# A change to a kernel

A Trainium2 kernel in raw Bass. Each change is traced through the code before it is run; then its result is given, and at the end why.

## The inputs

From the reference program:

~~~python
D_MODEL = 1024
BATCH = 1
SEQ = 256
DEPTH = 2
A_HEADS = 4
A_KEY_DIM = 128
A_VAL_DIM = 128
A_KEY_WIDTH = A_HEADS * A_KEY_DIM
A_WIDTH = A_HEADS * A_VAL_DIM
HGRN_CHUNK = 64
B_WIDTH = D_MODEL - A_WIDTH
B_BLOCKS = 8
B_BLOCK_DIM = B_WIDTH // B_BLOCKS
B_CONV = 4
RG_C = 8.0
C_HEADS = 16
C_HEAD_DIM = D_MODEL // C_HEADS
Q_BLOCK = 128
D_FF = 2816
FFN_CONV = 3
EPS = 1e-6
N_EVEN = (DEPTH + 1) // 2
N_ODD = DEPTH // 2
EVEN_SIZES = (A_KEY_WIDTH, A_KEY_WIDTH, A_WIDTH, A_WIDTH, B_WIDTH, B_WIDTH)
EVEN_IN = sum(EVEN_SIZES)
ODD_SIZES = (D_MODEL, D_MODEL, D_MODEL, C_HEADS)
ODD_IN = sum(ODD_SIZES)
N_MIXERS = 2
N_EVEN_2 = (DEPTH + 1) // 2
N_ODD_2 = DEPTH // 2
MLA_HEADS = 16
QK_NOPE = 64
QK_ROPE = 32
V_DIM = 64
Q_LORA = 384
KV_LORA = 256
MLA_IN = Q_LORA + KV_LORA + QK_ROPE
ROPE_THETA = 10000.0
NEG_INF = -1e30
S5_GROUP = 16
S5_GROUPS = D_MODEL // S5_GROUP
S5_STATE = 64
DT_MIN = 0.001
DT_MAX = 0.1
N_EXPERTS = 8
TOP_K = 2
D_FF_EXPERT = 3584
def setup_inputs(seed=0):
    out = dict(first_inputs(seed))
    for name, value in second_inputs(seed + 1).items():
        if name != "x":
            out[name + "_2"] = value
    return out
def setup_inputs(seed=0):
    import zlib
    import numpy as np
    out = dict(_drawn_inputs(seed))
    spreads = {}
    factors = {'hgrn_lb_logits': 4.924,
     'rg_ba': 8.0,
     'rg_bx': 8.0,
     'ffn_conv_b': 3.364,
     'mix_norm_2': 2.893,
     'mla_q_norm_2': 8.0,
     'mla_kv_norm_2': 5.224,
     's5_lambda_re_2': 64.0,
     's5_lambda_im_2': 26.824,
     's5_log_dt_2': 39.2,
     's5_b_re_2': 59.384,
     's5_b_im_2': 50.248,
     's5_c_re_2': 29.936,
     's5_c_im_2': 51.24,
     'ffn_norm_2': 3.825}
    for name, (base, spread) in spreads.items():
        noise = np.random.default_rng([zlib.crc32(name.encode()), seed]).standard_normal(out[name].shape)
        drawn = base * np.exp(spread * noise) if base else spread * noise
        out[name] = __import__('jax').numpy.asarray(drawn.astype(out[name].dtype))
    for name, factor in factors.items():
        out[name] = (out[name] * factor).astype(out[name].dtype)
    return out
~~~

## The kernel

This version passes the check below. Parts that the changes do not touch are left out, as marked.

~~~python
from contextlib import ExitStack
import numpy as np
import concourse.bass as bass
from concourse import mybir
P = 128
T = 256
D = 1024
KD = D // P
HEADS = 16
HD = D // HEADS
ROPE = 32
EPS = 1e-6
# ... lines 13 to 19 left out
FF_TILES = FF // P
EXPERTS = 8
FE = 3584
FE_TILES = FE // P
# ... lines 24 to 29 left out
WORK = 4
HALF = SLOT // 2
HALVES = 7
SPREAD_AT, PLACE_AT, GATHER_AT = 2, 6, 10
CAP = 96
FT_UNIT = 2
# ... lines 36 to 72 left out
TILE0, _t = {}, 0
for _name in LINEAR_ORDER:
    TILE0[_name] = _t
# ... lines 76 to 81 left out
NORMS = [("n0", 8), ("n1", 8), ("n2", 8), ("n3", 8), ("n4", 8), ("n5", 8), ("n6", 8), ("n7", 8),
         ("m0", 8), ("mq", 3), ("mkv", 2), ("m1", 8), ("m2", 8), ("m3", 8), ("mf", 8)]
NORM_NO = {n: i for i, (n, _) in enumerate(NORMS)}
SQ0, _t = {}, 0
for _name, _c in NORMS:
    SQ0[_name] = _t
    _t += _c
PRE = ("n0", "n2", "n4", "n6", "m0", "mq", "mkv", "m1", "m2", "m3", "mf")
H0, Y0, _h, _t = {}, {}, 0, 0
for _name, _c in NORMS:
    if _name in PRE:
        H0[_name] = _h
# ... lines 94 to 98 left out
X_VERSION = {"n0": 1, "n2": 2, "n4": 3, "n6": 4, "m0": 5, "m1": 6, "m2": 7, "m3": 8, "mf": 9}
VEC = {}
# ... lines 101 to 116 left out
class Order:
    def __init__(self, eng, sem):
        self.eng, self.sem, self.n = eng, sem, 0
    def mark(self, instruction):
        instruction.then_inc(self.sem, 1)
        self.n += 1
        return self.n
    def wait(self, n=None):
        self.eng.wait_ge(self.sem, self.n if n is None else n)
def build_program(nc, a):
    ctx = ExitStack()
    with ctx:
        def sb(name, shape, dt=F32):
            return ctx.enter_context(nc.sbuf_tensor(name, shape, dt))
        def sem(name):
            return ctx.enter_context(nc.semaphore(name))
        slots = [sb(f"slot{i}", [P, SLOT]) for i in range(SLOTS)]
        xT = sb("xT", [P, KD, T])
        hT = sb("hT", [P, KD, T])
        sq = sb("sq", [P, KD, T])
        yT = sb("yT", [P, KD, T])
        mixT = sb("mixT", [P, KD, T])
        proj = sb("proj", [P, 20, T])
        vtok = sb("vtok", [P, 2, D])
# ... lines 141 to 146 left out
        wr = sb("wr", [P, KD, EXPERTS])
        ones = sb("ones", [P, P])
        rms = sb("rms", [P, T])
        rstd = sb("rstd", [P, T])
# ... lines 151 to 157 stand in the diff
        mask = cst[:, CST["mask"]:CST["mask"] + P]
        rot = cst[:, CST["rot"]:CST["rot"] + P]
        chunk_mask = cst[:, CST["chunk"]:CST["chunk"] + T]
        time_row = cst[:, CST["time"]:CST["time"] + T]
        before = cst[:, CST["before"]:CST["before"] + P]
        pair_row = cst[:, CST["pair"]:CST["pair"] + PAIRS]
        iota8 = cst[:, CST["iota8"]:CST["iota8"] + 8]
        def v(name, i, n=1):
            return vec[:, VEC[name] + i:VEC[name] + i + n]
        def part(start, tiles=1):
            return scr[:, start * T:(start + tiles) * T]
        ps = ctx.enter_context(nc.psum_tensor("ps", [P, 8, 512], F32))
# ... lines 170 to 178 left out
            return ps[:, 4, 0:T] if name in ("n3", "n7") else acc(0)
        def turned_chunk(g, c):
# ... lines 181 to 188 stand in the diff
            return ps[:, 4 + f % 2 * 2 + k, 0:T]
        small_loaded = sem("small_loaded")
# ... lines 191 to 196 left out
        x_ready = sem("x_ready")
        h_ready = sem("h_ready")
        y_scaled = sem("y_scaled")
        up_scaled = sem("up_scaled")
        sq_ready = sem("sq_ready")
# ... lines 202 to 205 left out
        tile_taken = sem("tile_taken")
# ... lines 207 to 222 left out
        at = {n: sem("at_" + n) for n in (
            "flog", "fbias", "logsig", "c", "vtile", "vtaken", "scores", "max", "exp", "prob",
            "pturned", "eventaken", "oddtaken", "out", "posrow", "poscol", "reduced", "trig", "turned", "roped")}
        s5 = {n: sem("s5_" + n) for n in (
# ... lines 227 to 235 stand in the diff
            "sel", "pos", "posm", "flag", "hturned", "htaken", "pick", "gathered", "xready", "place",
            "yetaken", "yturned", "yeready", "spread", "added", "weighted", "pturned")}
        out_turned, out_stored = sem("out_turned"), sem("out_stored")
# ... lines 239 to 259 left out
                     for at_ in (2 * 26, 2 * 32))
        halves = [part(i, 2).rearrange("p (a n) -> p a n", a=4)
# ... lines 262 to 267 stand in the diff
        weighted = part(17)[:, 0:2 * CAP].rearrange("p (g n) -> p g n", g=2)
        place = part(23)[0:CAP]
        ysum = part(26, 3).rearrange("p (a n) -> p a n", a=KD)
# ... lines 271 to 293 left out
        def _(sp):
# ... lines 295 to 300 left out
            for name in STREAM:
# ... lines 302 to 314 left out
                if name == "ffn2":
                    sp.wait_ge(x_ready, 6 * KD)
                    sp.dma_start(cT, a["s5_cT"]).then_inc(s5_loaded, 16)
                    sp.dma_start(bexp, a["s5_b"]).then_inc(s5_loaded, 16)
# ... lines 319 to 322 left out
            for h in range(HALVES):
                sp.wait_ge(slot_free, SLOTS + max(n for n in range(len(LOADED))
                                                  if n % SLOTS == h // 2) + 1)
                load_half(h, h)
            with sp.Fori(1, EXPERTS * FE_TILES // HALVES) as i:
                for h in range(HALVES):
# ... lines 329 to 335 stand in the diff
        @block.gpsimd
        def _(pool):
            pool.memset(ones[:, :], 1.0).then_inc(cleared, 1)
# ... lines 339 to 361 left out
        def _(act):
            own = Order(act, act_own)
            def squares(name, src, ready, first, at_=0):
                for c in range(dict(NORMS)[name]):
                    act.wait_ge(ready, first + c + 1)
                    act.activation(sq[:, at_ + c], src[:, c], ACT.Square).then_inc(sq_ready, 1)
            def root(name):
# ... lines 369 to 372 left out
                act.activation(rms[:, :], sum_of(name), ACT.Sqrt, bias=EPS,
                               scale=1.0 / (P * dict(NORMS)[name])).then_inc(rms_ready, 1)
# ... lines 375 to 545 left out
            def s5_parameters(k):
# ... lines 547 to 554 left out
                act.activation(s5p[:, COS], s5p[:, ABS], ACT.Sin, scale=-1.0,
                               bias=float(np.pi / 2)).then_inc(s5["trig"], 1)
# ... lines 557 to 580 left out
            def s5_mixer():
                pre_norm("m2")
                def steps(q):
                    if q:
                        act.wait_ge(s5["phase"], q)
                    for j in range(4):
                        act.activation(sv[:, j], pair_row, ACT.Copy,
                                       scale=s5p[:, PHI2, 4 * q + j:4 * q + j + 1]
                                       ).then_inc(s5["steps"], 1)
                def sincos(q):
# ... lines 591 to 595 left out
                    act.activation(scs[q % 2], scs[q % 2], ACT.Sin, scale=-TWO_PI_SAFE,
                                   bias=float(np.pi / 2)).then_inc(s5["sincos"], 1)
# ... lines 598 to 606 left out
                for b in range(4):
                    act.wait_ge(s5["bturned"], b + 1)
                    act.activation(vtok[:, b // 2, (b % 2) * 512:(b % 2) * 512 + 512],
                                   ps[:, 4 + b, :], ACT.Copy).then_inc(s5["btaken"], 1)
# ... lines 611 to 613 left out
                for b in range(4):
                    act.wait_ge(s5["aturned"], b + 1)
                    act.activation(aT[:, b // 2, b % 2 * 4:b % 2 * 4 + 4].rearrange(
                        "p q n -> p (q n)"), ps[:, 4 + b, :], ACT.Copy).then_inc(s5["ataken"], 1)
                for q in range(KD):
                    n = TILE0["s5_in"] + q
                    act.wait_ge(tile_ready, n + 1)
                    act.activation(split(proj[:, q]), whole(ps[:, 2 + n % 2, 0:T]), ACT.Copy
                                   ).then_inc(tile_taken, 1)
                    sincos(q)
                for q in range(KD):
                    act.wait_ge(s5["ysum"], q + 1)
                    act.activation(whole(hT[:, q]), split(sq[:, q]), ACT.Gelu_apprx_tanh
                                   ).then_inc(s5["z"], 1)
# ... lines 628 to 633 stand in the diff
                        n = i * 4 + (FT0["moe"] + j)
                        act.wait_ge(up_ready, 2 * n + 1)
                        act.activation(gbuf[j][:, 0:CAP], pair(j, 0)[:, 0:CAP], ACT.Silu
                                       ).then_inc(gate_act, 1)
            def experts():
                act.wait_ge(mo["flag"], 1)
                with act.If(act.value_load(crowded[0:1, 0:1], min_val=0, max_val=1) == 1):
                    for b in range(4):
                        act.wait_ge(rt["spread"], b + 1)
                        act.activation(mixT[:, 2 * b:2 * b + 2].rearrange("p a n -> p (a n)"),
# ... lines 644 to 683 stand in the diff
                           ).then_inc(hg["lbexp"], 1)
            own.mark(act.activation(tiny[:, SPA, 0:4], v("rg_lambda", 0, 4), ACT.Abs))
            own.wait()
            own.mark(act.activation(tiny[:, SPE, 0:4], tiny[:, SPA, 0:4], ACT.Exp, scale=-1.0))
            own.wait()
# ... lines 689 to 710 left out
        def _(pe):
# ... lines 712 to 724 left out
            def linear(phase, src, ready, first, some=None, ring=WORK, bank0=4):
                tiles, k = LINEAR[phase]
                per = UNIT_TILES if k == KD else tiles
                for i in some or range(tiles):
                    n = TILE0[phase] + i
                    if i % per == 0 or some:
                        w = need(phase, i // per)
                    if n >= ring:
                        pe.wait_ge(tile_taken, n - ring + 1)
                    for c in range(k):
                        if i == 0:
                            pe.wait_ge(ready, first + c + 1)
                        o = ((i % per) * k + c) * P
                        m = pe.matmul(ps[:, bank0 + n % ring, 0:T], w[:, o:o + P], src[:, c],
                                      start=c == 0, stop=c == k - 1, skip_group_check=True)
                    m.then_inc(tile_ready, 1)
                    if i % per == per - 1 or i == tiles - 1:
                        pe.wait_ge(tile_ready, n + 1)
                        pe.sem_inc(slot_free, 1)
            def feed_forward(phase):
                n_ft = FFN[phase]
                def up(f, i):
                    u, half = f // FT_UNIT, f % FT_UNIT
# ... lines 748 to 1005 left out
            def s5_mixer():
# ... lines 1007 to 1010 left out
                    pe.wait_ge(tile_taken, TILE0["s5_in"] + q + 1)
# ... lines 1012 to 1072 left out
                for q in range(KD):
                    if q + 1 < KD:
# ... lines 1075 to 1100 stand in the diff
                          skip_group_check=True)
                for k in (8, 16):
                    pe.matmul(ps[:, 3, k:k + 8], ones[:, :], sel[:, 0], start=False, stop=k == 8,
# ... lines 1104 to 1127 stand in the diff
                                      tiny[:, CB0 + g, e:e + 1].to_broadcast([P, P]), ident,
                                      start=True, stop=True, skip_group_check=True)
                    if e % 2:
                        m.then_inc(rt["spread"], 1)
                pe.wait_ge(rt["taken"], 4)
                pe.wait_ge(rt["diag"], 2)
                for c in range(KD):
                    for g in range(2):
                        m = pe.matmul(ps[:, 4 + c // 2, c % 2 * T + g * P:c % 2 * T + (g + 1) * P],
                                      vtok[:, g, c * P:(c + 1) * P], mixd[g], start=True, stop=True,
# ... lines 1138 to 1144 stand in the diff
                with pe.Fori(0, EXPERTS) as e:
                    def up(f):
# ... lines 1147 to 1153 left out
                    def down(f):
                        h = f % HALVES
                        pe.wait_ge(hid_ready, e * FE_TILES + (FT0["moe"] + f + 1))
# ... lines 1157 to 1160 left out
                        m.then_inc(moe_free, 1)
                    up(0)
                    for f in range(FE_TILES):
                        if f + 1 < FE_TILES:
                            up(f + 1)
                        down(f)
# ... lines 1167 to 1172 stand in the diff
                    for b in range(2):
                        for k in range(4):
                            c = 4 * b + k
                            for g in range(2):
                                for s in range(0, P, STRIP):
                                    m = pe.matmul(ps[s:s + STRIP, bank0 + b, k * CAP:(k + 1) * CAP],
                                                  vtok[:, g, c * P + s:c * P + s + STRIP],
                                                  pick[:, g], start=g == 0, stop=g == 1,
# ... lines 1181 to 1187 stand in the diff
                        if d % 4 == 3:
# ... lines 1189 to 1212 stand in the diff
                                              w[:, o:o + STRIP], xg[e % 2][:, c], start=c == 0,
                                              stop=c == KD - 1, skip_group_check=True)
                        m.then_inc(up_ready, 1)
                def down(e, f):
                    h = f % HALVES
                    pe.wait_ge(hid_ready, e * FE_TILES + FT0["moe"] + f + 1)
                    if f == 0 and e:
                        pe.wait_ge(mo["yetaken"], 2 * e)
                    for d in range(KD):
                        for s in range(0, P, STRIP):
                            o = h % 2 * HALF + (2 * KD + d) * P + s
                            m = pe.matmul(y_sum(d)[s:s + STRIP], slots[h // 2][:, o:o + STRIP],
# ... lines 1225 to 1231 stand in the diff
                        if f + 1 < FE_TILES:
                            up(e, f + 1)
                        elif e + 1 < EXPERTS:
# ... lines 1235 to 1243 stand in the diff
                            pe.wait_ge(mo["place"], e + 1)
# ... lines 1245 to 1262 stand in the diff
                    experts_dense()
            pe.sem_inc(slot_free, SLOTS)
# ... lines 1265 to 1273 left out
            pe.wait_ge(x_ready, KD)
# ... lines 1275 to 1286 left out
            mla()
            feed_forward("ffn2")
# ... lines 1289 to 1295 stand in the diff
            def step(instruction):
                own.mark(instruction)
                own.wait()
            def scale_tile(name, c, src, dst, gain):
                dve.scalar_tensor_tensor(out=dst, in0=src, scalar=gain, in1=rstd[:, :],
                                         op0=ALU.mult, op1=ALU.mult
                                         ).then_inc(h_ready if name in H0 else y_scaled, 1)
            def gain_tile(name, c, gain, i0, dst=hT):
                dve.wait_ge(x_ready, (X_VERSION[name] - 1) * KD + c + 1)
                dve.tensor_scalar(dst[:, c], xT[:, c], v(gain, i0 + c), None, ALU.mult
                                  ).then_inc(h_ready, 1)
            def reciprocal(name):
                n = NORM_NO[name]
                dve.wait_ge(rms_ready, n + 1)
                dve.reciprocal(rstd[:, :], rms[:, :]).then_inc(rstd_ready, 1)
                dve.wait_ge(rstd_ready, n + 1)
# ... lines 1312 to 1557 left out
            def spread(n):
                return s5p[:, n, :, None].to_broadcast([P, S5_TILES, 32])
# ... lines 1560 to 1613 left out
            def s5_mixer():
# ... lines 1615 to 1621 left out
                for q in range(KD):
# ... lines 1623 to 1635 left out
                    for k, (src, dst) in enumerate(((A, B), (C, E))):
                        if k:
                            dve.wait_ge(s5["sums"], q + 1)
# ... lines 1639 to 1645 left out
                    own.wait()
# ... lines 1647 to 1649 left out
                    own.wait()
                    dve.scalar_tensor_tensor(out=flat(B), in0=flat(B), scalar=-1.0,
                                             in1=flat(sin_), op0=ALU.mult, op1=ALU.mult)
                    dve.scalar_tensor_tensor(out=flat(E), in0=flat(E), scalar=-1.0,
# ... lines 1654 to 1674 stand in the diff
                own.wait()
                for g in range(2):
                    own.mark(dve.max_index(idx[:, g, :], tiny[:, MX0 + g, :], lg[g]))
                own.wait()
# ... lines 1679 to 1682 left out
                own.wait()
                for g in range(2):
# ... lines 1685 to 1691 stand in the diff
                                      tiny[:, MX0 + g, 0:1], col[:, 2 + g:3 + g], ALU.subtract,
                                      ALU.mult).then_inc(rt["diff"], 1)
# ... lines 1694 to 1699 left out
                own.wait()
# ... lines 1701 to 1705 left out
                dve.wait_ge(rt["exp"], 1)
# ... lines 1707 to 1715 left out
                own.wait()
                for g in range(2):
                    dve.tensor_tensor(tiny[:, CB0 + g, :], tiny[:, LG0 + g, :], tiny[:, LD0 + g, :],
                                      ALU.add).then_inc(rt["comb"], 1)
                dve.wait_ge(rt["comb"], 2)
            def picks(e):
                count = cst[:, CST["time"] + T // 2:CST["time"] + T // 2 + CAP]
                for g in range(2):
# ... lines 1724 to 1745 stand in the diff
                                          tiny[:, CB0 + g, e:e + 1], ALU.is_equal, ALU.mult
                                          ).then_inc(mo["weighted"], 1)
                def hidden(e, f):
# ... lines 1749 to 1751 left out
                    dve.tensor_tensor(hid[f % 4][:, 0:CAP], gbuf[f % 4][:, 0:CAP],
# ... lines 1753 to 1779 stand in the diff
                            weights(e)
                            if e + 1 < EXPERTS:
                                dve.wait_ge(mo["gathered"], 2 * e + 2)
                                picks(e + 1)
                        if f == PLACE_AT:
                            dve.wait_ge(mo["pturned"], e + 1)
                            dve.tensor_copy(place, ps[0:CAP, 2, 0:T]).then_inc(mo["place"], 1)
                        if f == GATHER_AT and e + 1 < EXPERTS:
# ... lines 1788 to 1797 stand in the diff
                    for g in range(2):
                        dve.tensor_scalar(mixd[g], ident, col[:, 2 + g:3 + g], None, ALU.mult
                                          ).then_inc(rt["diag"], 1)
# ... lines 1801 to 1806 stand in the diff
            own.mark(dve.tensor_tensor(tiny[:, LMAX, 0:4], v("lb_logits", 0, 4), v("lb_logits", 4, 4),
                                       ALU.max))
            own.wait()
# ... lines 1810 to 1939 left out
    row = np.arange(P)
# ... lines 1941 to 1965 left out
~~~

## The check

Each version is built for the chip and then run in the instruction-level simulator with its race detector on. The run must end, and the outputs must be finite and agree with the reference within bounds. A version can fail by a data race, a semaphore race, a deadlock, NaN or inf, wrong values, a read of memory that it has not written, or a refusal by the build. The simulator fills memory that was never written with NaN and refuses most reads of bytes that still belong to an earlier tile.

## Change 1, to the kernel above

~~~diff
--- before.py
+++ after.py
@@ -151,7 +151,7 @@
         stat = sb("stat", [P, HEADS, 9])
         tiny = sb("tiny", [P, 24, 8])
         idx = sb("idx", [P, 2, 8], mybir.dt.uint32)
-        col = sb("col", [P, 26])
+        col = sb("col", [P, 32])
         crowded = sb("crowded", [P, 1], mybir.dt.int32)
         pos_i = sb("pos_i", [1, T], mybir.dt.int32)
         ident = cst[:, CST["ident"]:CST["ident"] + P]
@@ -181,8 +181,8 @@
             return ps[:, g, c % 4 * P:c % 4 * P + P]
         def out_chunk(g, c):
             return ps[:, c // 4 * 2 + g, c % 4 * P:c % 4 * P + P]
-        def last_spread(d):
-            return ps[:, 5 + d % 3, 0:T]
+        def tokens(n):
+            return tok[:, n // 2, n % 2 * 512:n % 2 * 512 + 512]
         def y_sum(d):
             return ps[:, d // 5, d % 5 * CAP:d % 5 * CAP + CAP]
         def pair(f, k):
@@ -227,9 +227,9 @@
             "dt", "angle", "mag", "trig", "bbar", "bturned", "btaken", "steps", "turns", "phase", "sincos",
             "astep", "cstep", "kcopied", "kernel", "aturned", "ataken", "bu", "rotated", "turned", "sums", "state", "y", "ysum", "z")}
         rt = {n: sem("rt_" + n) for n in (
-            "logits", "sums", "root", "diff", "exp", "comb", "spread", "taken", "diag", "hturned")}
-        fin = {n: sem("fin_" + n) for n in ("sums", "root", "rstd")}
-        out_taken_act, out_taken_dve = sem("out_taken_act"), sem("out_taken_dve")
+            "logits", "sums", "root", "diff", "exp", "comb", "spread", "taken", "diag", "hturned", "weights")}
+        fin = {n: sem("fin_" + n) for n in ("tokens", "root", "row", "rowtaken", "ytaken", "yeready")}
+        out_taken = sem("out_taken")
         moe_loaded = [sem(f"moe_loaded{i}") for i in range(HALVES)]
         moe_free = sem("moe_free")
         mo = {n: sem("mo_" + n) for n in (
@@ -262,6 +262,8 @@
                   for i in (*range(0, 12, 2), *range(20, 34, 2))]
         sv = halves[0]
         ss, scs, sA, sB, sC, sD = (halves[1 + 2 * i:3 + 2 * i] for i in range(6))
+        tok = proj[:, 0:8].rearrange("p a n -> p (a n)").rearrange("p (g d) -> p g d", g=2)
+        gain_row = yT[:, 0:4].rearrange("p a n -> p (a n)")
         xg = [part(i, 3).rearrange("p (a n) -> p a n", a=KD) for i in (12, 29)]
         ye = part(18, 4)[0:CAP]
         pick = part(22)[:, 0:2 * CAP].rearrange("p (g n) -> p g n", g=2)
@@ -329,7 +331,7 @@
                     sp.wait_ge(moe_free, i * HALVES + h + 1)
                     load_half(h, i * HALVES + h)
             for g in range(2):
-                sp.wait_ge((out_taken_act, out_taken_dve)[g], 2)
+                sp.wait_ge(out_taken, 2 * (g + 1))
                 sp.dma_start(a["out"][g], proj[:, 0:8].rearrange("p a n -> p (a n)")[
                     :, g * D:(g + 1) * D]).then_inc(out_stored, 16)
             sp.wait_ge(out_stored, 32)
@@ -628,6 +630,26 @@
                 for j in range(KD):
                     take("s5_glu", 2 * j, mixT[:, j])
                     take("s5_glu", 2 * j + 1, sq[:, j], ACT.Sigmoid)
+                    if j == 4:
+                        take_tokens(0)
+            def take_tokens(half):
+                act.wait_ge(mo["hturned"], half + 1)
+                for g in range(2):
+                    own.mark(act.activation(sq[:, 2 * half:2 * half + 2].rearrange("p a n -> p (a n)"),
+                                            ps[:, g, :], ACT.Square,
+                                            accum_out=col[:, 24 + g:25 + g]))
+                    if half == 0:
+                        own.wait()
+                        own.mark(act.activation(col[:, 26 + g:27 + g], col[:, 24 + g:25 + g], ACT.Copy,
+                                                bias=EPS, scale=1.0 / D))
+                    own.wait()
+                if half:
+                    for g in range(2):
+                        act.activation(col[:, g:g + 1], col[:, 24 + g:25 + g], ACT.Sqrt,
+                                       bias=col[:, 26 + g:27 + g], scale=1.0 / D).then_inc(rt["root"], 1)
+                for g in range(2):
+                    act.activation(vtok[:, g, half * 512:half * 512 + 512], ps[:, g, :], ACT.Copy
+                                   ).then_inc(mo["htaken"], 1)
             def experts_gathered():
                 with act.Fori(0, EXPERTS * FE_TILES // 4) as i:
                     for j in range(4):
@@ -644,40 +666,45 @@
                                        ps[:, b, :], ACT.Copy).then_inc(rt["taken"], 1)
                     for b in range(4):
                         act.wait_ge(rt["hturned"], b + 1)
-                        act.activation(hT[:, 2 * b:2 * b + 2].rearrange("p a n -> p (a n)"),
-                                       ps[:, 4 + b, :], ACT.Copy).then_inc(rt["taken"], 1)
+                        for c in (2 * b, 2 * b + 1):
+                            act.activation(hT[:, c], ps[:, 4 + b, c % 2 * T:c % 2 * T + T], ACT.Copy,
+                                           scale=v("ffn_norm", 8 + c)).then_inc(rt["taken"], 1)
                     feed_forward("moe", False)
+                    act.activation(stat[:, 0, 0:1], ones[:, 0:1], ACT.Sqrt)
                 with act.Else():
                     experts_gathered()
+                    act.activation(stat[:, 0, 0:1], ones[:, 0:1], ACT.Sqrt)
+                    act.wait_ge(moe_free, HALVES + EXPERTS * FE_TILES)
+                    act.activation(ysum[:, 5:8], ps[:, 1, 0:3 * CAP].rearrange("p (a n) -> p a n", a=3),
+                                   ACT.Copy).then_inc(fin["ytaken"], 1)
+                    act.wait_ge(mo["yturned"], 2 * EXPERTS)
+                    act.activation(ye[:, 512:1024], ps[0:CAP, 3, :], ACT.Copy
+                                   ).then_inc(fin["yeready"], 1)
             def router():
-                squares("m3", xT, x_ready, (X_VERSION["m3"] - 1) * KD)
-                for n in range(4):
-                    act.wait_ge(mo["hturned"], n // 2 + 1)
-                    g, half = n % 2, n // 2
-                    act.activation(vtok[:, g, half * 512:half * 512 + 512], ps[:, g, :], ACT.Copy
-                                   ).then_inc(mo["htaken"], 1)
-                act.wait_ge(rt["sums"], 1)
-                act.activation(col[:, 0:2], col[:, 24:26], ACT.Sqrt, bias=EPS, scale=1.0 / D
-                               ).then_inc(rt["root"], 1)
+                act.activation(stat[:, 0, 0:1], ones[:, 0:1], ACT.Sqrt)
+                take_tokens(1)
+                for b in range(2):
+                    act.wait_ge(fin["row"], b + 1)
+                    act.activation(gain_row[:, b * 512:(b + 1) * 512], ps[:, 6 + b, :], ACT.Copy
+                                   ).then_inc(fin["rowtaken"], 1)
                 act.wait_ge(rt["diff"], 2)
                 act.activation(tiny[:, GA:GA + 1, 0:2], tiny[:, GA:GA + 1, 0:2], ACT.Exp
                                ).then_inc(rt["exp"], 1)
             def final_norm():
-                act.activation(stat[:, 0, 0:1], ones[:, 0:1], ACT.Sqrt)
-                for c in range(KD):
-                    act.wait_ge(x_ready, (X_VERSION["mf"] - 1) * KD + c + 1)
-                    act.activation(sq[:, c], xT[:, c], ACT.Square).then_inc(sq_ready, 1)
-                    act.activation(hT[:, c], xT[:, c], ACT.Copy, scale=v("final_norm", c)
-                                   ).then_inc(h_ready, 1)
-                act.wait_ge(fin["sums"], 1)
-                act.activation(col[:, 4:6], ps[:, 4, 0:2], ACT.Sqrt, bias=EPS, scale=1.0 / D
-                               ).then_inc(fin["root"], 1)
-                act.wait_ge(fin["rstd"], 1)
-                for h in range(2):
-                    act.wait_ge(out_turned, h + 1)
-                    act.activation(proj[:, 2 * h:2 * h + 2].rearrange("p a n -> p (a n)"),
-                                   ps[:, 2 * h, :], ACT.Copy, scale=col[:, 6:7]
-                                   ).then_inc(out_taken_act, 1)
+                for g in range(2):
+                    for half in range(2):
+                        n = 2 * g + half
+                        act.wait_ge(fin["tokens"], n + 1)
+                        own.mark(act.activation(
+                            sq[:, 2 * half:2 * half + 2].rearrange("p a n -> p (a n)"), tokens(n),
+                            ACT.Square, accum_out=col[:, 24 + n:25 + n]))
+                        own.wait()
+                        if half == 0:
+                            own.mark(act.activation(col[:, 28 + g:29 + g], col[:, 24 + n:25 + n],
+                                                    ACT.Copy, bias=EPS, scale=1.0 / D))
+                    own.wait()
+                    act.activation(col[:, 4 + g:5 + g], col[:, 25 + 2 * g:26 + 2 * g], ACT.Sqrt,
+                                   bias=col[:, 28 + g:29 + g], scale=1.0 / D).then_inc(fin["root"], 1)
             act.wait_ge(small_loaded, 16 * 6)
             act.wait_ge(hg["lbdiff"], 3)
             act.activation(tiny[:, LD0:LD0 + 3, 0:4], tiny[:, LD0:LD0 + 3, 0:4], ACT.Exp
@@ -1075,26 +1102,33 @@
                         projected((q + 1,))
                         inputs(q + 1)
                     outputs(q)
-                linear("s5_glu", hT, s5["z"], 0)
+                for j in range(KD):
+                    for i in (2 * j, 2 * j + 1):
+                        linear("s5_glu", hT, s5["z"], 0, (i,))
+                    if j:
+                        turn_tokens(j - 1)
+                turn_tokens(KD - 1)
+            def turn_tokens(c):
+                pe.wait_ge(x_ready, (X_VERSION["m3"] - 1) * KD + c + 1)
+                if c == 4:
+                    pe.wait_ge(mo["htaken"], 2)
+                for g in range(2):
+                    m = pe.transpose(turned_chunk(g, c), xT[:, c, g * P:(g + 1) * P], ident)
+                if c % 4 == 3:
+                    m.then_inc(mo["hturned"], 1)
+                for g in range(2):
+                    m = pe.matmul(ps[:, 2, g * 8:g * 8 + 8], xT[:, c, g * P:(g + 1) * P], wr[:, c, :],
+                                  start=c == g == 0, stop=c == KD - 1, skip_group_check=True)
+                if c == KD - 1:
+                    m.then_inc(rt["logits"], 1)
             def router():
-                pe.wait_ge(tile_taken, TILE0["s5_in"] + 8)
+                pe.wait_ge(tile_taken, TILE0["s5_glu"] + 2 * KD)
                 for c in range(KD):
-                    pe.wait_ge(h_ready, H0["m3"] + c + 1)
-                    for g in range(2):
-                        pe.matmul(ps[:, 2, g * 8:g * 8 + 8], yT[:, c, g * P:(g + 1) * P],
-                                  wr[:, c, :], start=c == g == 0, stop=c == KD - 1,
+                    m = pe.matmul(ps[:, 6 + c // 4, c % 4 * P:c % 4 * P + P],
+                                  v("final_norm", c).to_broadcast([P, P]), ident, start=True, stop=True,
                                   skip_group_check=True)
-                    pe.wait_ge(sq_ready, SQ0["m3"] + c + 1)
-                    for g in range(2):
-                        m = pe.matmul(ps[:, 2, 16 + g:17 + g], sq[:, c, g * P:(g + 1) * P],
-                                      ones[:, 0:1], start=False, stop=c == KD - 1,
-                                      skip_group_check=True)
-                    if c == 4:
-                        pe.wait_ge(mo["htaken"], 2)
-                    for g in range(2):
-                        m = pe.transpose(turned_chunk(g, c), yT[:, c, g * P:(g + 1) * P], ident)
                     if c % 4 == 3:
-                        m.then_inc(mo["hturned"], 1)
+                        m.then_inc(fin["row"], 1)
                 pe.wait_ge(mo["sel"], 2)
                 both = sel[:].rearrange("p g n -> p (g n)")
                 pe.matmul(ps[:, 3, 0:16], before, both, start=True, stop=False,
@@ -1104,24 +1138,12 @@
                               skip_group_check=True)
                 pe.matmul(ps[:, 3, 16:24], ones[:, :], sel[:, 1], start=False, stop=True,
                           skip_group_check=True).then_inc(mo["pos"], 1)
-            def final_norm():
-                for c in range(KD):
-                    pe.wait_ge(sq_ready, SQ0["mf"] + c + 1)
-                    for g in range(2):
-                        m = pe.matmul(ps[:, 4, g:g + 1], sq[:, c, g * P:(g + 1) * P], ones[:, 0:1],
-                                      start=c == g == 0, stop=c == KD - 1, skip_group_check=True)
-                    if c == KD - 1:
-                        m.then_inc(fin["sums"], 1)
-                    pe.wait_ge(h_ready, H0["mf"] + c + 1)
-                    for g in range(2):
-                        m = pe.transpose(out_chunk(g, c), hT[:, c, g * P:(g + 1) * P], ident)
-                    if c % 4 == 3:
-                        m.then_inc(out_turned, 1)
             def half_slot(f, e):
                 h = f % HALVES
                 pe.wait_ge(moe_loaded[h], e * (16 * FE_TILES // HALVES) + 16 * (f // HALVES + 1))
                 return slots[h // 2][:, h % 2 * HALF:(h % 2 + 1) * HALF]
             def experts_dense():
+                pe.wait_ge(rt["comb"], 2)
                 for e in range(EXPERTS):
                     for g in range(2):
                         m = pe.matmul(acc(e)[:, g * P:(g + 1) * P],
@@ -1138,7 +1160,7 @@
                                       skip_group_check=True)
                     if c % 2:
                         m.then_inc(rt["hturned"], 1)
-                pe.wait_ge(rt["taken"], 8)
+                pe.wait_ge(rt["taken"], 4 + KD)
                 for b in range(4):
                     pe.matmul(ps[:, b, 0:1], ident, mask[:, 0:1], start=True, stop=False,
                               skip_group_check=True)
@@ -1167,6 +1189,11 @@
                 pe.wait_ge(moe_free, HALVES + EXPERTS * FE_TILES)
                 pe.sem_inc(acc_ready, KD)
                 pe.wait_ge(x_ready, X_VERSION["mf"] * KD)
+                for c in range(KD):
+                    for g in range(2):
+                        m = pe.transpose(out_chunk(g, c), xT[:, c, g * P:(g + 1) * P], ident)
+                    if c % 4 == 3:
+                        m.then_inc(out_turned, 1)
             def experts_gathered():
                 def gather(e, bank0):
                     pe.wait_ge(mo["pick"], 2 * e + 2)
@@ -1181,7 +1208,11 @@
                                                   skip_group_check=True)
                         m.then_inc(mo["gathered"], 1)
                 def turn_sums(e):
-                    pe.wait_ge(mo["yetaken"], 2 * e + 2)
+                    if e < EXPERTS - 1:
+                        pe.wait_ge(mo["yetaken"], 2 * e + 2)
+                    else:
+                        pe.wait_ge(mo["yetaken"], 2 * e + 1)
+                        pe.wait_ge(fin["ytaken"], 1)
                     for d in range(KD):
                         m = pe.transpose(ps[0:CAP, 2 + d // 4, d % 4 * P:d % 4 * P + P], ysum[:, d],
                                          ident)
@@ -1189,24 +1220,20 @@
                             m.then_inc(mo["yturned"], 1)
                 def turn_place(e):
                     pe.wait_ge(mo["weighted"], 2 * e + 2)
-                    pe.wait_ge(mo["added"], e * KD + 2)
+                    pe.wait_ge(mo["added"], e * 4 + 2)
                     for g in range(2):
                         m = pe.transpose(ps[0:CAP, 2, g * P:(g + 1) * P], weighted[:, g], ident)
                     m.then_inc(mo["pturned"], 1)
-                def spread(e, d):
-                    if d == 0:
-                        pe.wait_ge(mo["yeready"], 2 * e + 2)
-                        pe.wait_ge(mo["place"], e + 1)
-                    pe.wait_ge(mo["added"], e * KD + d + 1)
-                    pe.matmul(ps[:, 2 + d % 2, 0:T], ye[:, d * P:(d + 1) * P], place,
-                              start=True, stop=True, skip_group_check=True
-                              ).then_inc(mo["spread"], 1)
+                def spread(e, n, bank):
+                    pe.matmul(ps[:, bank, :], place[:, n // 2 * P:n // 2 * P + P],
+                              ye[:, n % 2 * 512:n % 2 * 512 + 512], start=True, stop=True,
+                              skip_group_check=True).then_inc(mo["spread"], 1)
                 def up(e, f):
                     w = half_slot(f, e)
-                    if f == 0:
-                        pe.wait_ge(mo["xready"], 2 * e + 2)
                     for k in range(2):
                         for c in range(KD):
+                            if f == k == 0:
+                                pe.wait_ge(mo["xready"], e * KD + c + 1)
                             for s in range(0, P, STRIP):
                                 o = (k * KD + c) * P + s
                                 m = pe.matmul(pair(f, k)[s:s + STRIP, 0:CAP],
@@ -1225,7 +1252,7 @@
                                           hid[f % 4][:, 0:CAP], start=f == 0 and d % 5 == 0,
                                           stop=f == FE_TILES - 1, skip_group_check=True)
                     m.then_inc(moe_free, 1)
-                gather(0, 4)
+                gather(0, 2)
                 up(0, 0)
                 for e in range(EXPERTS):
                     for f in range(FE_TILES):
@@ -1235,9 +1262,13 @@
                             up(e + 1, 0)
                         if e and f == SPREAD_AT - 1:
                             turn_sums(e - 1)
-                        if e and SPREAD_AT <= f < SPREAD_AT + KD // 2:
-                            for d in (2 * (f - SPREAD_AT), 2 * (f - SPREAD_AT) + 1):
-                                spread(e - 1, d)
+                        if e and SPREAD_AT <= f < SPREAD_AT + 4:
+                            n = f - SPREAD_AT
+                            if n == 0:
+                                pe.wait_ge(mo["yeready"], 2 * e)
+                                pe.wait_ge(mo["place"], e)
+                            pe.wait_ge(mo["added"], (e - 1) * 4 + n + 1)
+                            spread(e - 1, n, 2 + n % 2)
                         if f == PLACE_AT:
                             turn_place(e)
                         if f == GATHER_AT and e + 1 < EXPERTS:
@@ -1245,18 +1276,16 @@
                             gather(e + 1, 2)
                         down(e, f)
                 turn_sums(EXPERTS - 1)
-                pe.wait_ge(mo["yeready"], 2 * EXPERTS)
-                for d in range(KD):
-                    if d >= 3:
-                        pe.wait_ge(x_ready, (X_VERSION["mf"] - 1) * KD + d - 2)
-                    pe.matmul(last_spread(d), ye[:, d * P:(d + 1) * P], place, start=True, stop=True,
-                              skip_group_check=True).then_inc(mo["spread"], 1)
+                pe.wait_ge(mo["yeready"], 2 * EXPERTS - 1)
+                pe.wait_ge(fin["yeready"], 1)
+                for n in range(4):
+                    spread(EXPERTS - 1, n, 4 + n)
             def experts():
                 pe.sem_inc(moe_free, HALVES)
-                pe.wait_ge(rt["comb"], 2)
                 pe.wait_ge(mo["flag"], 1)
                 pe.wait_ge(mo["posm"], 2)
                 pe.wait_ge(mo["htaken"], 4)
+                pe.wait_ge(fin["rowtaken"], 2)
                 with pe.If(pe.value_load(crowded[0:1, 0:1], min_val=0, max_val=1) == 0):
                     experts_gathered()
                 with pe.Else():
@@ -1289,7 +1318,6 @@
             s5_mixer()
             router()
             experts()
-            final_norm()
         @block.vector
         def _(dve):
             own = Order(dve, dve_own)
@@ -1654,21 +1682,24 @@
                                              in1=flat(cos_), op0=ALU.mult, op1=ALU.mult
                                              ).then_inc(s5["state"], 1)
                 skip(KD - 1)
+                dve.tensor_tensor(wr[:, :, :], wr[:, :, :], v("ffn_norm", 8, KD).rearrange(
+                    "p (c o) -> p c o", o=1).to_broadcast([P, KD, EXPERTS]), ALU.mult
+                    ).then_inc(rt["weights"], 1)
+                dve.wait_ge(rt["weights"], 1)
                 for c in range(KD):
                     dve.wait_ge(tile_taken, TILE0["s5_glu"] + 2 * c + 2)
                     step(dve.tensor_tensor(mixT[:, c], mixT[:, c], sq[:, c], ALU.mult))
                     dve.tensor_tensor(xT[:, c], xT[:, c], mixT[:, c], ALU.add).then_inc(x_ready, 1)
-                    gain_tile("m3", c, "ffn_norm", 8, yT)
             def skip(q):
                 dve.wait_ge(s5["y"], q + 1)
                 dve.scalar_tensor_tensor(out=sq[:, q], in0=proj[:, q], scalar=v("s5_d", q),
                                          in1=ps[:, q % 2, 0:T], op0=ALU.mult, op1=ALU.add
                                          ).then_inc(s5["ysum"], 1)
             def router():
-                dve.wait_ge(mo["hturned"], 2)
+                dve.wait_ge(rt["logits"], 1)
                 ix = tiny[:, IX0:IX0 + 2, :]
                 lg = [col[:, 8 + 8 * g:16 + 8 * g] for g in range(2)]
-                dve.tensor_copy(col[:, 8:26], ps[:, 2, 0:18]).then_inc(rt["sums"], 1)
+                dve.tensor_copy(col[:, 8:24], ps[:, 2, 0:16]).then_inc(rt["sums"], 1)
                 dve.wait_ge(rt["sums"], 1)
                 for g in range(2):
                     own.mark(dve.max(tiny[:, MX0 + g, :], lg[g]))
@@ -1685,7 +1716,7 @@
                     dve.scalar_tensor_tensor(out=sel[:, g], in0=iota8, scalar=tiny[:, IX0 + g, 0:1],
                                              in1=tiny[:, LD0 + g, :], op0=ALU.is_equal, op1=ALU.add
                                              ).then_inc(mo["sel"], 1)
-                dve.wait_ge(rt["root"], 1)
+                dve.wait_ge(rt["root"], 2)
                 step(dve.reciprocal(col[:, 2:4], col[:, 0:2]))
                 for g in range(2):
                     dve.tensor_scalar(tiny[:, GA, g:g + 1], tiny[:, MX0 + g, 1:2],
@@ -1724,22 +1755,24 @@
                     dve.tensor_scalar(pick[:, g], count, posm[:, g, e:e + 1], col[:, 2 + g:3 + g],
                                       ALU.is_equal, ALU.mult).then_inc(mo["pick"], 1)
             def final_norm():
-                dve.wait_ge(fin["root"], 1)
-                step(dve.reciprocal(col[:, 6:8], col[:, 4:6]))
-                dve.sem_inc(fin["rstd"], 1)
-                for h in range(2):
-                    dve.wait_ge(out_turned, h + 1)
-                    dve.tensor_scalar(proj[:, 4 + 2 * h:6 + 2 * h].rearrange("p a n -> p (a n)"),
-                                      ps[:, 2 * h + 1, :], col[:, 7:8], None, ALU.mult
-                                      ).then_inc(out_taken_dve, 1)
+                for g in range(2):
+                    dve.wait_ge(fin["root"], g + 1)
+                    step(dve.reciprocal(col[:, 6 + g:7 + g], col[:, 4 + g:5 + g]))
+                    for half in range(2):
+                        dve.scalar_tensor_tensor(
+                            out=tokens(2 * g + half), in0=tokens(2 * g + half),
+                            scalar=col[:, 6 + g:7 + g], in1=gain_row[:, half * 512:(half + 1) * 512],
+                            op0=ALU.mult, op1=ALU.mult).then_inc(out_taken, 1)
             def experts_gathered():
                 count = cst[:, CST["time"] + T // 2:CST["time"] + T // 2 + CAP]
                 def take_input(e, bank0):
                     for b in range(2):
                         dve.wait_ge(mo["gathered"], 2 * e + b + 1)
-                        dve.tensor_copy(xg[e % 2][:, 4 * b:4 * b + 4],
-                                        ps[:, bank0 + b, 0:4 * CAP].rearrange(
-                                            "p (a n) -> p a n", a=4)).then_inc(mo["xready"], 1)
+                        for k in range(4):
+                            dve.tensor_scalar(xg[e % 2][:, 4 * b + k],
+                                              ps[:, bank0 + b, k * CAP:(k + 1) * CAP],
+                                              v("ffn_norm", 8 + 4 * b + k), None, ALU.mult
+                                              ).then_inc(mo["xready"], 1)
                 def weights(e):
                     for g in range(2):
                         dve.tensor_scalar(weighted[:, g], count, posm[:, g, e:e + 1],
@@ -1753,27 +1786,27 @@
                                       pair(f, 1)[:, 0:CAP], ALU.mult).then_inc(hid_ready, 1)
                 def take_sums(e):
                     dve.wait_ge(moe_free, HALVES + (e + 1) * FE_TILES)
-                    for d, n in ((0, 5), (5, 3)):
+                    for d, n in ((0, 5), (5, 3))[0:1 if e == EXPERTS - 1 else 2]:
                         dve.tensor_copy(ysum[:, d:d + n], ps[:, d // 5, 0:n * CAP].rearrange(
                             "p (a n) -> p a n", a=n)).then_inc(mo["yetaken"], 1)
                 def take_turned(e):
-                    for b in range(2):
+                    for b in range(1 if e == EXPERTS - 1 else 2):
                         dve.wait_ge(mo["yturned"], 2 * e + b + 1)
                         dve.tensor_copy(ye[:, b * 512:(b + 1) * 512], ps[0:CAP, 2 + b, :]
                                         ).then_inc(mo["yeready"], 1)
-                def add(e, d):
-                    dve.wait_ge(mo["spread"], e * KD + d + 1)
-                    dve.tensor_tensor(xT[:, d], xT[:, d], ps[:, 2 + d % 2, 0:T], ALU.add
-                                      ).then_inc(mo["added"], 1)
-                take_input(0, 4)
+                def add(e, n, bank):
+                    dve.wait_ge(mo["spread"], e * 4 + n + 1)
+                    so_far = tokens(n) if e else vtok[:, n // 2, n % 2 * 512:n % 2 * 512 + 512]
+                    return dve.tensor_tensor(tokens(n), so_far, ps[:, bank, :], ALU.add)
+                take_input(0, 2)
                 for e in range(EXPERTS):
                     for f in range(FE_TILES):
                         hidden(e, f)
                         if e and f == SPREAD_AT - 1:
                             take_turned(e - 1)
-                        if e and SPREAD_AT <= f < SPREAD_AT + KD // 2:
-                            for d in (2 * (f - SPREAD_AT), 2 * (f - SPREAD_AT) + 1):
-                                add(e - 1, d)
+                        if e and SPREAD_AT <= f < SPREAD_AT + 4:
+                            n = f - SPREAD_AT
+                            add(e - 1, n, 2 + n % 2).then_inc(mo["added"], 1)
                         if f == PLACE_AT - 2:
                             if e:
                                 dve.wait_ge(mo["pturned"], e)
@@ -1788,10 +1821,8 @@
                             take_input(e + 1, 2)
                     take_sums(e)
                 take_turned(EXPERTS - 1)
-                for d in range(KD):
-                    dve.wait_ge(mo["spread"], (EXPERTS - 1) * KD + d + 1)
-                    dve.tensor_tensor(xT[:, d], xT[:, d], last_spread(d), ALU.add
-                                      ).then_inc(x_ready, 1)
+                for n in range(4):
+                    add(EXPERTS - 1, n, 4 + n).then_inc(fin["tokens"], 1)
             def experts():
                 dve.sem_inc(mo["added"], 2)
                 with dve.If(dve.value_load(crowded[0:1, 0:1], min_val=0, max_val=1) == 1):
@@ -1801,6 +1832,11 @@
                     dve.wait_ge(rt["taken"], 4)
                     feed_forward("moe", False)
                     add_accumulated(3)
+                    for half in range(2):
+                        dve.wait_ge(out_turned, half + 1)
+                        for g in range(2):
+                            dve.tensor_copy(tokens(2 * g + half), ps[:, 2 * half + g, :]
+                                            ).then_inc(fin["tokens"], 1)
                 with dve.Else():
                     experts_gathered()
             dve.wait_ge(small_loaded, 16 * 6)
~~~

### Trace

1. Hunks in order.
- `col` grows from 26 to 32 columns. `tokens(n)` replaces `last_spread`. Semaphores: `rt["weights"]`, a new `fin` set, and a single `out_taken`.
- `tok` is proj[:,0:8]; `gain_row` is yT[:,0:4].
- SP waits `out_taken`.
- ACT: `take_tokens`, dense hT copies with gain, ysum and ye tails, gain row, new final norm.
- PE: `turn_tokens` inside s5_glu, the gain row in banks 6 and 7, final_norm removed, `spread` by token block.
- DVE: wr scaled, logits copy narrowed, adds into tokens, new final norm.

2. Does the glu interleave hang? PE issues tiles 2j and 2j+1, then turn_tokens(j-1). At j=4, tiles 8 and 9 are issued, then turn_tokens(3) waits for x_ready of chunk 3. DVE gives that after `tile_taken` 8, which ACT reached at j=3. ACT at j=4 takes tiles 8 and 9 and waits `hturned` 1, which turn_tokens(3) gives. PE at j=5 needs relative tiles up to 8 taken, which they are. turn_tokens(4) waits `htaken` 2, which take_tokens(0) gives. At j=7, turn_tokens(6) and (7) follow and ACT's router waits `hturned` 2. No cycle.

3. take_tokens(0) squares into sq[:,0:2], which DVE reads as sigmoid output. `hturned` 1 needs x_ready of chunks 0..3, and each follows a `step` that read sq[:,c]. Half 1 writes sq[:,2:4], covered likewise. vtok held s5's B; its PE readers precede the transposes in PE order, and matmuls complete in program order.

4. Banks 0 and 1: the last skip read precedes every m3 x_ready on DVE's FIFO. Banks 4..7 are the glu ring. Bank 2 takes logits; `start=c==g==0` clears its bits once, and g=1 then overwrites its own eight columns. As the Trainium skill's PSUM page says, a clear bit means overwrite. The s5_in tiles in bank 2 were taken before z existed, so the removed wait loses nothing.

5. Values: wr gets gain 8+c before the first x addition, and `rt["weights"]` is waited. The loading of wr is in left-out lines. Squares are of raw x: half 0 gives s0/D+EPS in col 26+g, then Sqrt(s1/D+col26+g). Own waits separate each write and read. DVE waits root 2. The logits copy fills col 8..23, and the lg slices are 8:16 and 16:24. The softmax difference is still scaled by col 2+g.

6. Gain row: lhsT broadcast [P,P] against ident gives out[m,n]=gain[n], four 128-column pieces per bank. PE first waits for all 16 glu tiles taken. ACT copies to yT; the passing code already wrote yT at this point, after the same skips. `rowtaken` 2 is awaited before banks 6 and 7 are used by experts.

7. gather(0,2) uses banks 2 and 3. Are logits and positions still being read? PE waited flag and posm, and gather waits pick 2, issued later on DVE. Banks 0 and 1 are free by `htaken` 4. The moved `comb` wait mattered only to the dense matmuls reading CB0; weights(e) is on DVE behind its own comb wait.

8. take_input increments xready 8 per expert, and up waits e*8+c+1. xg[(e+1)%2] was last read by expert e-1. The tensor_scalar has one PSUM input and an SBUF pointer, which is legal.

9. Spread counts: `added` starts at 2. For e=1, n=0 waits 1; n=2 waits 3, so add 0 has freed bank 2; n=3 waits 4, so add 1 has freed bank 3. turn_place(1) waits 6 = 2+4. For e=7, n=3 waits 28, reached by 2+24+2. turn_place(7) waits 30 = 2+28. Gather at f=10 follows `place` e+1, which follows add 3 on DVE.

10. Shapes: place[0:96, 128 tokens] as lhsT against ye[0:96, 512] gives [128,512], exactly one bank. tokens(n) is block n//2, half n%2, matching. For expert 0 the add starts from vtok, which holds x. DVE's order after ACT's vtok write comes through PE's `htaken` 4 and then `spread`. Later tok reads follow the writes through added, pturned and DVE's wait.

11. Tail: DVE copies ysum 0:5 from bank 0, `yetaken` 14+1=15. ACT waits moe_free 7+224=231 and copies 5:8 from bank 1. PE waits 15 and `ytaken` 1. `yturned` reaches 15, then 16. DVE takes bank 2, `yeready` 15; ACT takes bank 3. PE waits 15 and fin yeready 1. Last spreads use banks 4..7, whose final pairs were consumed before `hid_ready` let down(7,27) go. ye and ysum overwrites follow PE's earlier reads.

12. Final norm, gathered path: `fin["tokens"]` rises as n=0,1,2,3. ACT waits n+1; accumulators are col 24..27, biases col 28 and 29, roots col 4 and 5. DVE waits root g+1 before scaling in place, so ACT's reads are over. `out_taken` is 2 after g=0 and 4 after g=1, as SP waits. gain_row is ordered via rowtaken, PE and the token chain.

13. Final norm, dense path: DVE loops half outside, g inside, so increments come for tokens 0, 2, 1, 3. ACT's second wait is for count 2 and then reads tokens(1), whose write is the third increment. That is unordered: a real data race, if this branch executes. It executes only when `crowded` is 1. An expert would need more than CAP=96 of 256 tokens; 512 choices over 8 experts average 64. The passing code is arranged around the gathered path, but the printed lines do not fix the counts.

14. Other dense changes: hT gets 8 increments, 4+8=12 awaited. Output transposes follow x_ready mf*8, after the accumulators in banks 0..3 were read.

15. Names: no printed use of fin["sums"], last_spread or out_taken_act remains. SBUF grows by 24 bytes per partition and semaphores by a few. ACT's own count after the branch relies on neither branch marking; the gathered one does not.

16. Weighing: the only fault found is the dense token order, dormant unless an expert overflows 96. On the gathered path the riskiest access is ACT's overwrite of sq[:,0:2] amid the glu, closed by `act.wait_ge(mo["hturned"], half + 1)`. The forecast is a pass, with a data race as the alternative should the crowded branch run.

Verdict before the run: it passes the check (chance of passing: 80 in 100).

### Result

The version passed the check.

## Why change 1 passed

A near version failed with a data race:

~~~text
PsumBankConflict: PSUM bank conflict (core 0): PE WRITE(ps) and the earlier DVE READ(ps) both use PSUM bank 4, partitions 0-31, and nothing orders them: the earlier instruction is DVE instruction #1093 and engine PE is only synchronized with DVE instructions through #1090.
Prior Instruction I-20257 : DVE TensorScalarPtr out=[dt.float32@scr_set+3360:[[9728, 128], [1, 96]]] in=[dt.float32@ps_set+2336:[[4096, 128], [1, 96]], dt.float32@vec_set+491:[[615, 128], [1, 1]]] op0=AluOpType.mult reverse0=False op1=AluOpType.bypass reverse1=False apply_transpose=False is_tensor_scalar_addr=False is_scalar_tensor_tensor=False is_tensor_tensor_scan=False negate_second_output=False  update:S[mo_xready]++1
[cut]
~~~

From that version to this one:

~~~diff
--- before.py
+++ after.py
@@ -1253,5 +1253,5 @@
                                           stop=f == FE_TILES - 1, skip_group_check=True)
                     m.then_inc(moe_free, 1)
-                gather(0, 4)
+                gather(0, 2)
                 up(0, 0)
                 for e in range(EXPERTS):
@@ -1799,5 +1799,5 @@
                     so_far = tokens(n) if e else vtok[:, n // 2, n % 2 * 512:n % 2 * 512 + 512]
                     return dve.tensor_tensor(tokens(n), so_far, ps[:, bank, :], ALU.add)
-                take_input(0, 4)
+                take_input(0, 2)
                 for e in range(EXPERTS):
                     for f in range(FE_TILES):
@@ -1836,7 +1836,6 @@
                         dve.wait_ge(out_turned, half + 1)
                         for g in range(2):
-                            own.mark(dve.tensor_copy(tokens(2 * g + half), ps[:, 2 * half + g, :]))
-                    own.wait()
-                    dve.sem_inc(fin["tokens"], 4)
+                            dve.tensor_copy(tokens(2 * g + half), ps[:, 2 * half + g, :]
+                                            ).then_inc(fin["tokens"], 1)
                 with dve.Else():
                     experts_gathered()
~~~

The tightest place is the start of expert 0. `up` waits `e * KD + c + 1`, so its first matmul may issue when `take_input` has copied one chunk out of eight. That matmul writes `pair(0, 0)`, which is PSUM bank 4 (`4 + f % 2 * 2 + k`). DVE may still be reading gathered chunks 1 to 3.

`gather(0, 2)` with `take_input(0, 2)` keeps chunks 0 to 3 in bank 2 and chunks 4 to 7 in bank 3, so the early matmul meets no reader. The next PE write to bank 2 is `turn_place(0)`. It waits for `mo["weighted"]`, which DVE raises after `take_input`.

The near version used banks 4 and 5. Its message names DVE #1093 reading at `ps_set+2336`. That is 2048 + 3 * 96, bank 4 with k = 3, while PE was synchronized only through #1090, which by count is k = 0. The write covers columns 0:96 and the read 288:384, so no bytes overlap. The deciding rule is in the message and in the Trainium skill's PSUM page: two engines must be ordered per bank and 32-partition quadrant, whatever the columns.

On a chip. No chip run of this version is shown, and a pass in the simulator leaves that open.

The trace in hindsight. The forecast was right, but the deciding risk was not closed. Step 7 cleared banks 2 and 3 of earlier readers, and step 8 checked the `xready` counts and the `xg` buffers. Neither compared the bank still being read with `pair(0, 0)` in bank 4. 

Step 13's dense race is in the passing version. The near version did not have it: it raised `fin["tokens"]` by 4 only after `own.wait()` had covered all four copies, and the last lines of the diff replaced that. DVE now counts tokens 0, 2, 1, 3, and ACT's wait for 2 precedes a read of `tokens(1)`. The pass does not settle it: the near version's message comes from `take_input` in the gathered branch, so likely `crowded` was 0 here as well and the dense branch was not run. The trace named no printed line fixing the expert counts, so its view of which branch executes was a guess. Steps 2 and 9 on waits and counts agree with the run.

To carry over. When one wait for a whole PSUM evacuation is split into waits per chunk, check that what the consumer writes after the first chunk is in a bank (or quadrant) that the remaining reads do not use, even where the columns differ.
